# A change to a kernel

A Trainium2 kernel in raw Bass. Each change is traced through the code before it is run; then its result is given, and at the end why.

## The inputs

From the reference program:

~~~python
D_MODEL = 1024
BATCH = 1
SEQ = 128
DEPTH = 2
DEC_BATCH = 1
DEC_SEQ = 1024
PAST_LEN = 128
GRID_W = 64
HEAD_DIM = 64
ATT_HEADS = 8
ATT_KV_HEADS = 2
ATT_GROUP = ATT_HEADS // ATT_KV_HEADS
ATT_WIDTH = ATT_HEADS * HEAD_DIM
KV_WIDTH = ATT_KV_HEADS * HEAD_DIM
M_HEADS = 4
M_DIM = 64
M_WIDTH = M_HEADS * M_DIM
G_GROUPS = 4
G_WIDTH = D_MODEL - ATT_WIDTH - M_WIDTH
CHUNK = 128
Q_BLOCK = 128
D_FF = 4 * D_MODEL
ROPE_BASE = 10000.0
EPS = 1e-6
DEEPNORM_ALPHA = (2 * DEPTH) ** 0.25
DEEPNORM_BETA = (8 * DEPTH) ** -0.25
PROJ_SIZES = (ATT_WIDTH, KV_WIDTH, KV_WIDTH, M_WIDTH, M_WIDTH, M_WIDTH, M_WIDTH, 4 * M_HEADS, G_WIDTH, G_WIDTH)
PROJ_WIDTH = ATT_WIDTH + 2 * KV_WIDTH + 4 * M_WIDTH + 4 * M_HEADS + 2 * G_WIDTH
kernel_name = "hybrid_diffusion_prefix_step"
_drawn_inputs = setup_inputs
def setup_inputs(seed: int = 0) -> dict:
    key = jax.random.key(seed)
    ks = jax.random.split(key, 32)
    nrm = lambda k, shape, s: jax.random.normal(k, shape, jnp.float32) * s
    D = D_MODEL
    gate_off = jnp.array([0.0, 3.0, 0.0, 3.0], jnp.float32)[None, :, None]
    return {
        "x_prompt": nrm(ks[0], (BATCH, SEQ, D), 1.0),
        "x_sample": nrm(ks[1], (DEC_BATCH, DEC_SEQ, D), 1.0),
        "c": nrm(ks[2], (DEC_BATCH, D), 1.0),
        "cache_attn_k": nrm(ks[3], (DEC_BATCH, DEPTH, PAST_LEN, ATT_KV_HEADS, HEAD_DIM), 1.0),
        "cache_attn_v": nrm(ks[4], (DEC_BATCH, DEPTH, PAST_LEN, ATT_KV_HEADS, HEAD_DIM), 1.0),
        "state_mlstm_C": nrm(ks[5], (DEC_BATCH, DEPTH, 2, M_HEADS, M_DIM, M_DIM), 0.1),
        "state_mlstm_n": nrm(ks[6], (DEC_BATCH, DEPTH, 2, M_HEADS, M_DIM), 0.1),
        "state_mlstm_m": nrm(ks[7], (DEC_BATCH, DEPTH, 2, M_HEADS), 0.5),
        "c_ctx": nrm(ks[8], (D,), 1.0),
        "w_mod": nrm(ks[9], (DEPTH, D, 6 * D), 0.5 * D ** -0.5),
        "b_mod": nrm(ks[10], (DEPTH, 6 * D), 0.1),
        "w_in": nrm(ks[11], (DEPTH, D, PROJ_WIDTH), D ** -0.5),
        "q_norm_g": 1.0 + nrm(ks[12], (DEPTH, HEAD_DIM), 0.1),
        "k_norm_g": 1.0 + nrm(ks[13], (DEPTH, HEAD_DIM), 0.1),
        "mlstm_gate_b": gate_off + nrm(ks[14], (DEPTH, 4, M_HEADS), 0.3),
        "gmlp_ln_g": 1.0 + nrm(ks[15], (DEPTH, G_WIDTH), 0.1),
        "gmlp_ln_b": nrm(ks[16], (DEPTH, G_WIDTH), 0.02),
        "gmlp_ws": nrm(ks[17], (DEPTH, G_GROUPS, CHUNK, CHUNK), CHUNK ** -0.5),
        "gmlp_bs": 1.0 + nrm(ks[18], (DEPTH, G_GROUPS, CHUNK), 0.1),
        "w_out": nrm(ks[19], (DEPTH, D, D), DEEPNORM_BETA * D ** -0.5),
        "ln1_g": 1.0 + nrm(ks[20], (DEPTH, D), 0.1),
        "ln1_b": nrm(ks[21], (DEPTH, D), 0.02),
        "w_ff1": nrm(ks[22], (DEPTH, D, D_FF), D ** -0.5),
        "w_ff2": nrm(ks[23], (DEPTH, D_FF, D), DEEPNORM_BETA * D_FF ** -0.5),
        "ln2_g": 1.0 + nrm(ks[24], (DEPTH, D), 0.1),
        "ln2_b": nrm(ks[25], (DEPTH, D), 0.02),
    }
def setup_inputs(seed=0):
    import zlib
    import numpy as np
    out = dict(_drawn_inputs(seed))
    spreads = {}
    factors = {'cache_attn_k': 8.0,
     'cache_attn_v': 8.0,
     'state_mlstm_C': 8.0,
     'state_mlstm_n': 8.0,
     'state_mlstm_m': 8.0,
     'q_norm_g': 8.0,
     'gmlp_ln_g': 3.964,
     'gmlp_ln_b': 8.0,
     'gmlp_bs': 4.636}
    for name, (base, spread) in spreads.items():
        noise = np.random.default_rng([zlib.crc32(name.encode()), seed]).standard_normal(out[name].shape)
        drawn = base * np.exp(spread * noise) if base else spread * noise
        out[name] = jnp.asarray(drawn.astype(out[name].dtype))
    for name, factor in factors.items():
        out[name] = (out[name] * factor).astype(out[name].dtype)
    return out
~~~

## The kernel

This version passes the check below. Parts that the changes do not touch are left out, as marked.

~~~python
from contextlib import ExitStack
import numpy as np
import concourse.bass as bass
from concourse import mybir
ALU = mybir.AluOpType
ACT = mybir.ActivationFunctionType
AX = mybir.AxisListType
F32 = mybir.dt.float32
F32R = mybir.dt.float32r
P = 128
D = 1024
KT = D // P
SEQ = 128
DEC_SEQ = 1024
NS = DEC_SEQ // P
NT = NS + 1
TOK = NT * P
GRP = 3 * P
NL = 2
HD = 64
HQ, HKV = 8, 2
HG = HQ // HKV
MH = 4
FF = 4 * D
HC = 4 * P
NFF = FF // HC
W = 512
EPS = 1e-6
# ... lines 29 to 35 stand in the diff
G_IN, G_OUT, G_FF = 5, 2, 2 * NFF
GROUPS = G_IN + G_OUT + G_FF
RAW = 4
# ... lines 39 to 49 left out
START = 8
# ... lines 51 to 77 left out
C_ID, C_MF, C_MB, C_BM, C_SEL, C_SELP = 0, 128, 256, 384, 514, 514 + 8
# ... lines 79 to 125 left out
def build(nc, x_in, cond, w_mod, m_slots, b_mod, b_cols, w_slots, consts, rope, cache_k, cache_v, state0, row_in,
# ... lines 127 to 131 left out
    with ExitStack() as ctx:
        a_w = 16512
        a_b = a_w + (2 * SLOTS + RAW) * W * 4
        a_z = a_b + NT * ZW * 4
# ... lines 136 to 138 left out
        def region(start, end):
            free = [start]
            def place(name, shape, dt=F32, rows=P):
                t = nc.alloc_sbuf_tensor_at(name, [rows, *shape], dt, offset=free[0])
                free[0] += (int(np.prod(shape)) * 4 + 31) // 32 * 32
                assert free[0] <= end, (name, free[0] - end)
                return t
            return place
# ... lines 147 to 169 left out
        lnb2 = put("lnb2", [2, D])
# ... lines 171 to 179 left out
        gate2 = put("gate2", [2, D])
        lcol2 = put("lcol2", [2, KT])
        put = region(a_z, a_z + NT * W * 4)
        for m in (1, 2):
            f_hi[m], f_lo[m] = put(f"f_hi{m}", [TOK], F32R), put(f"f_lo{m}", [TOK], F32R)
        for m, o in enumerate((a_z + NT * W * 4, a_z, a_z + 2 * TOK * 4)):
            f_sq[m] = region(o + TOK * 4, o + 2 * TOK * 4)(f"f_sq{m}", [TOK])
        put = region(a_a, a_m)
        hi_f, lo_f = put("hi_f", [KT, TOK]), put("lo_f", [KT, TOK])
        put = region(a_a, a_m)
        put = region(a_a, a_m)
        hi = put("hi", [KT, TOK], F32R)
        lo = put("lo", [KT, TOK], F32R)
        put = region(a_z, a_a)
        r_r = put("r_r", [TOK], rows=ROWS)
# ... lines 195 to 200 stand in the diff
        wt = put("wt", [2, MH, P])
        wt2 = put("wt2", [2, MH, P])
        gt = region(a_z + 11456, a_wt2)("gt", [3, P])
        vext = put("vext", [MH, VE])
        kT = put("kT", [2, P])
        qbd = put("qbd", [2, 2, P])
        a_hn = a_wt2 + 2 * MH * P * 4 + 1056 + 1024 + 2048
        hn = put("hn", [2, MH, VE])
        hh = put("hh", [2, MH, HD])
        stg = put("stg", [2, W])
        selc = put("selc", [2 * MH])
        selr = put("selr", [2 * MH], F32R)
        mrow = put("mrow", [5, NT], rows=ROWS)
        dec = put("dec", [8, 2, 2])
        den = put("den", [2, 2, MH])
        wst = put("wst", [4, P])
        glnb = put("glnb", [2, 256])
        bst = put("bst", [4])
        gk = put("gk", [HD])
        put = region(a_hn, a_hn + 2080)
        selp = put("selp", [4, P])
        put = region(a_hn, a_hn + 4128)
        ktmp = put("ktmp", [5, HKV, HD])
# ... lines 224 to 240 left out
        ident = put("ident", [P])
# ... lines 242 to 258 left out
        lcol = put("lcol", [2, KT])
# ... lines 260 to 287 left out
        ps = ctx.enter_context(nc.psum_tensor("ps", [P, 8, 512], F32))
# ... lines 289 to 302 left out
        S = dict((n, sem(n)) for n in names)
        w_ld = [sem(f"w_ld{j}") for j in range(RAW)]
        x_ld = [sem(f"x_ld{j}") for j in range(3)]
        mod_w_ld = [sem(f"mod_w_ld{j}") for j in range(NCH)]
        y_st = [sem(f"y_st{j}") for j in range(3)]
        X_BANKS = ((3, 4), (5, 7))
        N_BANKS = ((0, 1), (2, 6))
        T_BANKS = ((4, 5), (6, 7))
        G_BANK, FIRST_BANK = (2, 5), (0, 3)
        def x_half(t, n):
            o = t * ZW + n * (ZW - W)
            return xr[:, o:o + W]
        def x_halves(n):
            return xr[:, 0:NT * ZW].rearrange("p (t c) -> p t c", c=ZW)[:, :, n * (ZW - W):n * (ZW - W) + W]
        def x_row(t):
            return xr[:, t * ZW:t * ZW + 2 * (ZW - W)].rearrange("p (a b) -> p a b", a=2)[:, :, 0:W]
        def key_rows(n):
            return slice(HD, P) if n % 2 and n < NT else slice(0, HD)
# ... lines 321 to 327 stand in the diff
            return xrr[:].rearrange("p (t c) -> p t c", c=ZW)[:, t0:t1, W:W + P]
        def hidden_lo(m, t0, t1):
            if m < 3:
                return f_lo[m][:, t0 * P:t1 * P].rearrange("p (a b) -> p a b", b=P)
            return xrr[:].rearrange("p (t c) -> p t c", c=ZW)[:, t0:t1, W + P:W + 2 * P]
        def hidden_sq(m, t0, t1):
            if m < 3:
                return f_sq[m][:, t0 * P:t1 * P].rearrange("p (a b) -> p a b", b=P)
            return xr[:, 0:NT * ZW].rearrange("p (t c) -> p t c", c=ZW)[:, t0:t1, W + P:W + 2 * P]
# ... lines 337 to 340 left out
        def w_row(ap, k):
            return ap[:, k].rearrange("p (a b) -> p a b", b=W)
        def own(eng):
            eng.sem_inc(S["passed"], 1)
# ... lines 345 to 355 left out
        def walk(eng, L, step, between=None, ahead=None):
# ... lines 357 to 383 left out
        def split_hi(act, L, g, prev, js=range(SLOTS)):
            for j in js:
                act.wait_ge(w_ld[j % RAW], landed("w", slot(L, g, j)))
                if prev and j < SLOTS - 1:
                    act.wait_ge(S["w_used"], START + (SLOTS - 1) * (L * GROUPS + g - 1) + j + 1)
                elif prev:
                    act.wait_ge(*prev)
                act.copy(w_hi[:, j, :], w_raw[:, j % RAW, :]).then_inc(S["w_hi_done"], 1)
        def split_lo(dve, L, g, js=range(SLOTS)):
            for j in js:
                dve.wait_ge(S["w_hi_done"], slot(L, g, j) + 1)
                dve.tensor_tensor(w_lo[:, j, :], w_raw[:, j % RAW, :], w_hi[:, j, :].bitcast(F32),
                                  ALU.subtract).then_inc(S["w_lo_done"], 1)
# ... lines 397 to 405 left out
        def _(sp):
            sp.dma_start(ident[:], consts[:, C_ID:C_ID + P]).then_inc(S["const_ld"], 16)
            sp.dma_start(maskt[:].rearrange("p a b -> p (a b)"), consts[:, C_MF:C_MF + 2 * P]).then_inc(S["const_ld"], 16)
# ... lines 409 to 415 left out
            for i, (kind, n) in enumerate(RING):
# ... lines 417 to 431 left out
                sp.dma_start(w_raw[:, i % RAW, :], src).then_inc(w_ld[i % RAW], 16)
        @block.gpsimd
        def _(pool):
# ... lines 435 to 447 left out
            def gates_out(m):
                l, c = m // (3 * NCH), m % NCH
                pool.wait_ge(S["mod_row"], m + 1)
                own(pool)
# ... lines 452 to 456 left out
            def deviation(n, t, first):
                r = rs[:, t:t + 1]
                pool.wait_ge(S["ln_sq"], n + 1)
                pool.tensor_scalar(r, r, 1.0 / D, EPS, ALU.mult, ALU.add)
                pool.drain()
                ins = pool.tensor_tensor(r, r, half[:, 0:1], ALU.pow)
                if first:
                    pool.drain()
# ... lines 465 to 488 stand in the diff
                pool.memset(vext[:], 1.0).then_inc(S["ml_zero"], 1)
# ... lines 490 to 494 left out
                own(pool)
                pool.dma_start(cs[:, 0], state0[L]).then_inc(S["cs_ld"], 16)
                pool.memset(cs[:, 9], 0.0).then_inc(S["ml_zero"], 1)
                def spill(s_, src, dst):
                    own(pool)
                    pool.dma_start(dst, src).then_inc(S["sp_out1" if s_ % 2 else "sp_out0"], 16)
                def states_out(d, h):
# ... lines 502 to 504 left out
                    if h == MH - 1:
                        pool.dma_start(m_out[L, d], mrow[32 * d:32 * d + MH, 3, NS:NT]).then_inc(S["st_out"], 16)
                for t in range(NT):
                    pool.wait_ge(S["kv_in"], NT * L + t + 1)
                    power(ss[:, t, HQ:HQ + HKV + 1]).then_inc(S["kv_rs"], 1)
# ... lines 510 to 520 left out
                for t in range(NT):
# ... lines 522 to 528 left out
                    if t == 2:
                        pool.wait_ge(S["m_num"], START + NT * L + 5)
                        pool.wait_ge(S["kv_out"], 32 * L + 32)
# ... lines 532 to 544 stand in the diff
                        pool.wait_ge(S["sp_out0"], 16 * (NT * L + 7))
                        pool.wait_ge(S["sp_out1"], 16 * (NT * L + 6))
                        own(pool)
                        pool.dma_start(zq[:, 0:4], zq_dram[0:4].rearrange("t p d -> p t d")).then_inc(S["zq_ld"], 16)
                        pool.dma_start(gq[:], qk_g[L]).then_inc(S["at_ld"], 16)
# ... lines 550 to 553 left out
                pool.tensor_copy(kst2[HD:P].rearrange("p a (b c) -> p (a b) c", c=P), spread(ones[HD:P], HKV * 10)).then_inc(S["k_ones"], 1)
                def residual_in():
                    if L:
                        for j in range(3):
                            pool.wait_ge(y_st[j], 16 * 3 * L)
                    pool.dma_start(x_halves(0), (y_out if L else x_in).rearrange("t p d -> p t d")[:, :, 0:W]).then_inc(S["xa_ld"], 16)
                    pool.wait_ge(S["mod_st"], stored(L))
                    for g in range(2):
                        for n in range(2):
                            pool.dma_start(gate[:, g, n * W:(n + 1) * W],
                                           gate_dram[L, 0, n, g].partition_broadcast(P)).then_inc(S["xa_ld"], 16)
# ... lines 565 to 597 left out
                pool.dma_start(x_halves(1), xin[:, :, W:D]).then_inc(S["xb_ld"], 16)
                for k in range(2):
                    pool.dma_start(lnb[:, k], ln_gb[L, k].partition_broadcast(P)).then_inc(S["xb_ld"], 16)
                for t in range(NT):
                    deviation(2 * NT * L + t, t, True)
                own(pool)
                pool.dma_start(lcol2[:], ln_cols[L][:, 2:4]).then_inc(S["lc2_ld"], 16)
                for g in range(2):
                    for n in range(2):
                        pool.dma_start(gate2[:, g, n * W:(n + 1) * W],
                                       gate_dram[L, 1, n, g].partition_broadcast(P)).then_inc(S["g2_ld"], 16)
                pool.wait_ge(S["xr_done"], NT * (L + 1))
                if L == 0:
                    pool.dma_start(rcon[:], row_in[1]).then_inc(S["row_ld"], 16)
                    pool.wait_ge(S["sc_st"], 16)
                    own(pool)
                    pool.dma_start(bcol[:].rearrange("p a b -> p (a b)"), b_cols).then_inc(S["bcol_ld"], 16)
                    pool.dma_start(scb[:].rearrange("p d c -> p (d c)"), sc_dram.partition_broadcast(P)).then_inc(S["scb_ld"], 16)
                    pool.wait_ge(S["gate_rows"], 1)
                    own(pool)
# ... lines 618 to 625 stand in the diff
                    pool.dma_start(y_out[t].rearrange("p (a b) -> p a b", b=W), x_row(t)).then_inc(y_st[t // 3], 16)
                for t in range(NT + 1):
                    if t < NT:
# ... lines 629 to 636 stand in the diff
        def _(act):
            for n in ("z_done", "ex_done", "r_done", "m_w", "o_cp", "sm_cp"):
# ... lines 639 to 641 left out
            act.copy(idr[:], ident[:])
            act.copy(mkr[:], maskt[:]).then_inc(S["mk_done"], 1)
            def hi_of(t, src, count):
                act.wait_ge(S["hf_done"], START + count + 1)
                act.copy(hi[:, :, bass.ds(t * P, P)], src.rearrange("p (k c) -> p k c", c=P)).then_inc(S["hi_done"], 1)
# ... lines 647 to 650 left out
            def modulated_next(L, t):
                n, u = 2 * NT * (L + 1) + t, t % 2
                act.wait_ge(S["xT_ps"], n + 1)
                for kt in range(KT // 2, KT):
                    act.activation(lo_row(t)[:, kt], ps[:, N_BANKS[u][1], (kt % 4) * P:(kt % 4 + 1) * P], ACT.Identity,
                                   bias=mixed(0, kt, int(t < NS)), scale=mixed(1, kt, int(t < NS)))
                act.drain()
                act.wait_ge(S["hf_done"], START + n + 1)
                act.copy(hi[:, :, t * P:(t + 1) * P], lo_row(t)).then_inc(S["hi_done"], 1)
            def modulated(L, t):
                n, u = 2 * NT * L + NT + t, t % 2
                act.wait_ge(S["xT_ps"], n + 1)
# ... lines 663 to 668 left out
            def z_tile(L, c, t, dst, src):
                act.wait_ge(S["z_ps"], START + 45 * L + 9 * c + t + 1)
                act.copy(dst, src).then_inc(S["z_done"], 1)
            def values_m(L, n, done):
                act.copy(vexts[n % 2][:, :, 0:HD], z[:, n, ZVM:ZVM + 256].rearrange("p (h e) -> p h e", e=HD)).then_inc(S[done], 1)
# ... lines 674 to 691 left out
            def weights(L, n, d):
# ... lines 693 to 697 left out
                else:
                    act.wait_ge(S["m_fin"], START + N - 1)
                    act.activation(ogs[n % 2][:], z[:, n, ZOM:ZOM + 256], ACT.Exp, scale=-1.0).then_inc(S["m_og"], 1)
# ... lines 701 to 705 left out
            for L in range(NL):
                def modulated_first(t):
                    u = t % 3
                    act.wait_ge(S["xT_ps"], t + 1)
# ... lines 710 to 715 left out
                if not L:
                    split_hi(act, 0, 0, None, range(RAW))
                    act.wait_ge(S["mod_col"], NCH)
                    modulated_first(0)
                    split_hi(act, 0, 0, None, range(RAW, SLOTS))
                    modulated_first(1)
                    modulated_first(2)
                def gate_rows(g):
                    if g == 2:
                        act.wait_ge(S["ml_ld"], 32 * L + 32)
# ... lines 726 to 732 stand in the diff
                                   bias=rcon[:, 1:2]).then_inc(S["gr_done"], 1)
                def turn(c, js=range(SLOTS)):
                    split_hi(act, L, c + 1, (S["z_ps"], START + 45 * L + 9 * c + 9), js)
# ... lines 736 to 743 stand in the diff
                        act.wait_ge(S["gt_zero"], 1)
                    if t > 2:
                        act.wait_ge(S["gt_tp"], NT * L + t - 2)
                    four = lambda ap, n: ap.rearrange("p (a b c) -> p a b c", a=2, b=2, c=n)[:, :, :, 0:MH]
                    act.copy(four(gt[:, t % 3], 32), four(ps[:, bank, 256:256 + 4 * MH], MH)).then_inc(S["gt_done"], 1)
                    z_tile(L, 0, t, z[:, t, ZUG:ZUG + 256], ps[:, bank, 0:256])
# ... lines 750 to 756 left out
                    act.drain()
                    act.activation(r_b[:], r_b[:], ACT.Ln, bias=1.0).then_inc(S["act_row"], 1)
# ... lines 759 to 764 stand in the diff
                        log_rows()
                    if t == 4:
# ... lines 767 to 770 left out
                        act.activation(r_d[:], r_d[:], ACT.Exp, scale=-1.0)
                        act.activation(mrow[:, 4], mrow[:, 4], ACT.Exp).then_inc(S["act_row"], 1)
# ... lines 773 to 779 stand in the diff
                    if s_ == NT - 1:
# ... lines 781 to 790 left out
                    z_tile(L, 3 + s_ // NT, t, stg[:, s_ % 2], ps[:, bank, :])
# ... lines 792 to 854 left out
                def normal1(t, n_=0):
                    act.wait_ge(S["ln_rstd"], 2 * NT * L + n_ + t + 1)
                    act.activation(x_row(t), x_row(t), ACT.Identity, bias=nbias[:, t:t + 1], scale=rs[:, t:t + 1]).then_inc(S["xn_done"], 1)
# ... lines 858 to 868 left out
                def hidden(i, b):
# ... lines 870 to 873 left out
                    act.activation(f, ps[:, b % 3, 0:GRP].rearrange("p (a b) -> p a b", b=P), ACT.Relu).then_inc(S["r_done"], 1)
# ... lines 875 to 881 left out
                def chunk(i):
# ... lines 883 to 887 left out
                    split_hi(act, L, 2 * i + 8, (S["h_ps"], START + 12 * (NFF * L + i) + 12), range(RAW, SLOTS))
                    hidden(i, 11)
                for i in range(NFF - 1):
                    chunk(i)
                    split_hi(act, L, 2 * i + 9, (S["f_ps"], START + 18 * (NFF * L + i) + 18))
                if L < NL - 1:
                    act.wait_ge(S["gate_tp"], 1)
                    act.wait_ge(S["mod_st"], stored(0))
                    own(act)
                    act.copy(modr[0:32, :], ps[0:32, 6, 0:P]).then_inc(S["gate_rows"], 1)
                chunk(NFF - 1)
                def squares2(t):
                    n = 2 * NT * L + NT + t
                    squares(n, t, x_row(t).rearrange("p a (b c) -> p a b c", c=P),
# ... lines 902 to 919 stand in the diff
        def _(dve):
            dve.memset(modr[:], 0.0)
            for n in ("hf_done", "u_done", "m_qk", "m_sw", "m_fin", "k_lo",
                      "mx_done", "oy_done", "q_lo_done", "y_lo", "xr_half", "flo_done", "f_acc"):
# ... lines 924 to 963 left out
            def modulate1(L, t):
                n, u = 2 * NT * L + t, t % 3
                dve.wait_ge(S["xT_ps"], n + 1)
# ... lines 967 to 971 left out
            def low(n, t, src):
                c = slice(t * P, (t + 1) * P)
                dve.wait_ge(S["hi_done"], n + 1)
                dve.tensor_tensor(lo[:, :, c], src.rearrange("p (k c) -> p k c", c=P),
                                  hi[:, :, c].bitcast(F32), ALU.subtract).then_inc(S["h_done"], 1)
            def b2(ap, n):
                return ap.unsqueeze(len(ap.shape)).broadcast_to([*ap.shape, n])
            def negated_mean(t, a, b):
                dve.drain()
                dve.tensor_scalar(nmean[:, t:t + 1], a, b, -1.0 / D, ALU.add, ALU.mult).then_inc(S["ln_mu"], 1)
            def normal(n, t, x, weights, done):
                dve.wait_ge(S["ln_sq"], n + 1)
                dve.scalar_tensor_tensor(x, x, nmean[:, t:t + 1], w_row(weights, 0), ALU.add, ALU.mult)
                dve.drain()
                dve.wait_ge(S["ln_rstd"], n + 1)
                dve.scalar_tensor_tensor(x, x, rs[:, t:t + 1], w_row(weights, 1), ALU.mult, ALU.add).then_inc(done, 1)
            def modulate2(L, t):
                n, u = 2 * NT * L + NT + t, t % 2
                dve.wait_ge(S["xT_ps"], n + 1)
                dve.wait_ge(S["h_done"], START + n - 1)
                for kt in range(KT // 2):
# ... lines 993 to 998 stand in the diff
                    modulate1(L, t)
                    if t:
                        low(2 * NT * L + t - 1, t - 1, hf[:, (t - 1) % 3])
                    else:
                        split_lo(dve, 0, 0, range(RAW, SLOTS))
# ... lines 1004 to 1009 left out
                def modulation(c, part):
                    for i in Z_CHUNKS.get(c, ())[part:part + 1] if L == 0 else ():
                        mod_rows(NCH + i, 3)
# ... lines 1013 to 1018 stand in the diff
                dve.memset(r_d[:], 0.0)
# ... lines 1020 to 1026 left out
                F, Bk = slice(0, MH), slice(32, 32 + MH)
# ... lines 1028 to 1120 left out
                def keys_normed(t):
                    k, v = stg[:, t % 2, 0:P].rearrange("p (a b) -> p a b", b=HD), stg[:, t % 2, 2 * P:W]
                    if t == 0:
                        dve.wait_ge(S["gm_ld"], 64 * L + 64)
# ... lines 1125 to 1129 left out
                    dve.tensor_tensor(k, k, spread(gk[:], HKV), ALU.mult).then_inc(S["gm_vn"], 1)
# ... lines 1131 to 1145 left out
                def keys_turned(t0, t1):
                    m_ = t1 - t0
                    k = z[:, t0:t1, 0:P].rearrange("p a (b c) -> p a b c", c=HD)
                    for v in range(HKV):
# ... lines 1150 to 1159 stand in the diff
                def weighted(n, between=None):
                    N = NT * L + n
# ... lines 1162 to 1224 left out
                for s_ in range(2 * NT):
# ... lines 1226 to 1235 left out
                    if s_ == 14:
                        dve.wait_ge(S["kva_ld"], 48 * (L + 1))
                        keys_turned(0, 5)
                    if s_ == 16:
                        dve.wait_ge(S["kvb_ld"], 32 * (L + 1))
# ... lines 1241 to 1277 left out
                def queries(t, g, parts=range(3)):
# ... lines 1279 to 1286 left out
                    elif 2 in parts:
                        dve.tensor_copy(qd[:, o:o + HG], qn[:, 0:HG * HD].rearrange("p (a b) -> p a b", b=HD).unsqueeze(2)
                                        .broadcast_to([P, HG, 2, HD])).then_inc(S["qd_done"], 1)
# ... lines 1290 to 1353 left out
                walk(dve, L, step, lambda js: split_lo(dve, L, 5, js), lambda: dve.wait_ge(S["zq_rest"], 16 * L + 16))
# ... lines 1355 to 1398 left out
                def weighted1(t):
                    dve.wait_ge(S["xT_ps"], 2 * NT * L + NT + t + 1)
                    dve.scalar_tensor_tensor(x_row(t), x_row(t), ALPHA, w_row(lnb, 0), ALU.mult, ALU.mult)
                    dve.drain()
                    dve.scalar_tensor_tensor(x_row(t), w_row(lnb, 1), ALPHA, x_row(t), ALU.mult, ALU.add).then_inc(S["xr_done"], 1)
# ... lines 1404 to 1429 left out
                def summed(i, s_, by_halves):
                    n = 18 * (NFF * L + i) + s_
                    t, h_ = output_blocks(by_halves)[s_]
                    dve.wait_ge(S["f_ps"], START + n + 1)
                    if not i and not s_:
                        dve.wait_ge(S["g2_ld"], 64 * (L + 1))
                    a, f = x_half(t, h_), ps[:, 3 + s_ % 3, :]
                    dve.tensor_tensor(f, f, gate2[:, int(t < NS), h_ * W:(h_ + 1) * W], ALU.mult)
                    dve.drain()
                    if i < NFF - 1:
                        dve.tensor_tensor(a, a, f, ALU.add).then_inc(S["f_acc"], 1)
                    else:
                        dve.scalar_tensor_tensor(a, a, 1.0, f, ALU.mult, ALU.add, accum_out=mv[:, t, h_:h_ + 1]).then_inc(S["f_acc"], 1)
# ... lines 1443 to 1488 left out
                for i in range(NFF - 1):
# ... lines 1490 to 1493 left out
                    for b in range(14, 17):
                        summed(i, b, True)
                    split_lo(dve, L, 2 * i + 9, range(RAW, SLOTS))
                    summed(i, 17, True)
                    dve.drain()
                chunk(NFF - 1)
                def modulate_next(t):
                    n, u = 2 * NT * (L + 1) + t, t % 2
                    dve.wait_ge(S["xT_ps"], n + 1)
                    for kt in range(KT // 2):
                        ins = dve.tensor_scalar(lo_row(t)[:, kt], ps[:, N_BANKS[u][0], kt * P:(kt + 1) * P],
                                                mixed(1, kt, int(t < NS)), mixed(0, kt, int(t < NS)), ALU.mult, ALU.add)
                    ins.then_inc(S["hf_done"], 1)
                def low_next(t):
# ... lines 1508 to 1539 stand in the diff
                    modulate_next(7)
# ... lines 1541 to 1548 stand in the diff
            for n in ("mod_ps", "u_ps", "m_tp", "m_D", "m_S", "m_num", "z_ps", "f_ps", "h_ps", "o_out", "s_ps", "pv_done", "ot_ps", "w_used"):
                if n != "mod_ps":
# ... lines 1551 to 1553 left out
            own(pe)
            def mod_slots(m, ks, bank):
# ... lines 1556 to 1558 left out
                for k in ks:
# ... lines 1560 to 1562 left out
                    else:
                        n = m * KT + k
                        src = w_raw[:, AT["m", n] % RAW]
                        pe.wait_ge(w_ld[AT["m", n] % RAW], landed("m", n))
# ... lines 1567 to 1570 left out
            def mod_turn(m, bank, at=0):
# ... lines 1572 to 1575 left out
                pe.transpose(ps[:, bank, at:at + 98], modr[0:98, :], ident[0:98, 0:98]).then_inc(S["mod_tp"], 1)
# ... lines 1577 to 1579 left out
            def product(out, a_hi, a_lo, b_hi, b_lo, first, last, used=None):
# ... lines 1581 to 1584 left out
                return pe.matmul(out, a_lo, b_hi, start=False, stop=last)
            def dense(L, g, t, bank, cols_, wait_w, last_tile, done):
                out = ps[:, bank, 0:cols_]
                a = slice(t * P, (t + 1) * P)
                for k in range(KT):
                    if wait_w:
                        pe.wait_ge(S["w_lo_done"], slot(L, g, k) + 1)
# ... lines 1592 to 1597 stand in the diff
                        pe.wait_ge(x_ld[t // 3], 16)
                    if t == 1:
                        pe.wait_ge(S["mod_col"], NCH)
                    if t > 1:
                        pe.wait_ge(S["hi_done"], t - 1)
                    for k in range(KT):
                        mm = pe.transpose(ps[:, T_BANKS[t % 2][k // 4], (k % 4) * P:(k % 4 + 1) * P], acc[:, t, k * P:(k + 1) * P], ident[:])
                    mm.then_inc(S["xT_ps"], 1)
                def gates_row(t):
# ... lines 1607 to 1609 left out
                    pe.transpose(ps[:, G_BANK[L], t % 3 * P:(t % 3 + 1) * P], gt[:, t % 3], ident[:]).then_inc(S["gt_tp"], 1)
# ... lines 1611 to 1613 left out
                else:
                    pe.wait_ge(S["f_acc"], START + 18 * NFF * L)
# ... lines 1616 to 1631 left out
                def rows_T():
# ... lines 1633 to 1638 left out
                    pe.wait_ge(S["ml_ld"], 32 * L + 32)
# ... lines 1640 to 1687 left out
                def gmlp(t):
                    pe.wait_ge(S["gm_vn"], NT * L + t + 1)
                    pe.wait_ge(S["gm_done"], NT * L + t)
                    for g in range(4):
                        mm = pe.matmul(ps[:, 0, g * HD:(g + 1) * HD], wst[:, g], stg[:, t % 2, 2 * P + g * HD:2 * P + (g + 1) * HD],
                                       start=True, stop=True)
                    mm.then_inc(S["gm_ps"], 1)
                for c in range(G_IN):
                    for t in range(NT):
# ... lines 1697 to 1703 left out
                            pe.wait_ge(S["h_done"], START + 2 * NT * L + t + 1)
                        pe.wait_ge(S["z_done"], START + 45 * L + x - (1 if s_ < 1 or s_ > NT + 2 else 0))
# ... lines 1706 to 1711 stand in the diff
                            if t in (2, 4, 6):
                                mod_turn(NCH + t // 2 - 1, 3, GRP)
# ... lines 1714 to 1878 left out
                def x_turned(t):
                    pe.wait_ge(S["xn_done"], 2 * NT * L + t + 1)
                    pe.wait_ge(S["hi_done"], 2 * NT * L + NT + t - 1)
                    for k in range(KT):
                        mm = pe.transpose(ps[:, X_BANKS[t % 2][k // 4], (k % 4) * P:(k % 4 + 1) * P], x_half(t, k // 4)[:, (k % 4) * P:(k % 4 + 1) * P], ident[:])
                    mm.then_inc(S["xT_ps"], 1)
# ... lines 1885 to 1901 left out
                def first_product(i):
                    if not i:
                        pe.wait_ge(S["xr_half"], START + 18 * L + 18)
                    for j, (m, g, ks) in enumerate(hidden_blocks() if i else first_blocks()):
# ... lines 1906 to 1914 left out
                        if ks[0] == 0:
                            pe.wait_ge(S["r_done"], START + n - 2)
# ... lines 1917 to 1925 left out
                def second_product(i, by_halves):
                    order = output_blocks(by_halves)
                    for s_, (t, hf_) in enumerate(order):
                        n = 18 * (NFF * L + i) + s_
                        if s_ in (0, 6, 12):
                            pe.wait_ge(S["flo_done"], START + 12 * (NFF * L + i) + 10 + s_ // 6)
                        pe.wait_ge(S["f_acc"], START + n - 2)
# ... lines 1933 to 1940 left out
                                         m == 0, m == 3, S["w_used"] if freed else None)
# ... lines 1942 to 1954 stand in the diff
                    pe.transpose(ps[0:32, 6, 0:P], gcol[:].rearrange("p j g c -> p (j g c)"), ident[:]).then_inc(S["gate_tp"], 1)
                for i in range(NFF):
                    if i == NFF - 1 and L < NL - 1:
                        gates_turned()
                    first_product(i)
# ... lines 1960 to 1966 stand in the diff
def layout(x_prompt, x_sample, c, cache_attn_k, cache_attn_v, state_mlstm_C, state_mlstm_n, state_mlstm_m,
# ... lines 1968 to 1972 left out
    out["x_in"] = np.concatenate([a["x_sample"].reshape(NS, P, D), a["x_prompt"].reshape(1, P, D)])
    out["cond"] = np.stack([a["c_ctx"].reshape(KT, P), a["c"].reshape(KT, P)], -1).transpose(1, 0, 2)
    wm = a["w_mod"].reshape(NL, KT, P, 12, NCH, P)[:, :, :, np.array(HALVES)].transpose(0, 3, 5, 1, 2, 4, 6)
# ... lines 1976 to 2022 left out
    def rows(v):
# ... lines 2024 to 2046 left out
~~~

## The check

Each version is built for the chip and then run in the instruction-level simulator with its race detector on. The run must end, and the outputs must be finite and agree with the reference within bounds. A version can fail by a data race, a semaphore race, a deadlock, NaN or inf, wrong values, a read of memory that it has not written, or a refusal by the build. The simulator fills memory that was never written with NaN and refuses most reads of bytes that still belong to an earlier tile.

## Change 1, to the kernel above

~~~diff
--- before.py
+++ after.py
@@ -29,7 +29,7 @@
 M_SCALE = HD ** -0.5
 ALPHA = (2 * NL) ** 0.25
 NEG = -1e30
-ZQM, ZKM, ZVM, ZOM, ZUG = 0, 256, 512, 768, 1024
+ZQM, ZKM, ZUG, ZVM, ZOM = 0, 256, 512, 768, 1024
 ZW = 1280
 ZQ, ZK, ZV = 0, 0, 128
 SLOTS = 8
@@ -195,6 +195,7 @@
         r_d = put("r_d", [TOK], rows=ROWS)
         r_b = put("r_b", [TOK], rows=ROWS)
         r_m = put("r_m", [TOK], rows=ROWS)
+        lnb0 = region(a_z, a_z + 2 * D * 4)("lnb0", [2, D])
         put = region(a_z, a_a)
         cs = put("cs", [NSLOT, 2, 2, VE])
         a_wt2 = a_z + 11456 + 2 * MH * P * 4
@@ -321,7 +322,7 @@
         def keys_of(t):
             return z[:, t, 0:P] if t < NS else z[:, 0, 2 * P:3 * P]
         def rope_of(t, which):
-            return z[:, t, W + which * HD:W + (which + 1) * HD]
+            return z[:, t, ZVM + which * HD:ZVM + (which + 1) * HD]
         def hidden_hi(m, t0, t1):
             if m < 3:
                 return f_hi[m][:, t0 * P:t1 * P].rearrange("p (a b) -> p a b", b=P)
@@ -465,24 +466,21 @@
                     ins = pool.tensor_tensor(nbias[:, t:t + 1], r, nmean[:, t:t + 1], ALU.mult)
                 ins.then_inc(S["ln_rstd"], 1)
             for L in range(NL):
+                def constants_in(l):
+                    pool.dma_start(selc[:], consts[:, C_SEL:C_SEL + 2 * MH]).then_inc(S["ml_ld"], 16)
+                    pool.dma_start(selp[:], consts[:, C_SELP:C_SELP + 4 * P].rearrange("p (a b) -> p a b", b=P)).then_inc(S["ml_ld"], 16)
+                    pool.dma_start(wst[:], ws_t[l]).then_inc(S["gm_ld"], 16)
+                    pool.dma_start(bst[:], bs_t[l]).then_inc(S["gm_ld"], 16)
+                    pool.dma_start(glnb[:], gln[l]).then_inc(S["gm_ld"], 16)
+                    pool.dma_start(gk[:], qk_g[l][:, 1]).then_inc(S["gm_ld"], 16)
+                    pool.dma_start(lcol[:], ln_cols[l][:, 0:2]).then_inc(S["lc_ld"], 16)
                 if not L:
                     pool.dma_start(rcon[:], row_in[0]).then_inc(S["row_ld"], 16)
                     pool.wait_ge(S["mod_ps"], NCH * KT)
                     pool.drain()
                     own(pool)
-                else:
-                    pool.wait_ge(S["f_acc"], START + 18 * NFF * L)
-                    pool.wait_ge(S["xT_ps"], 2 * NT * L + NT)
-                    own(pool)
-                if not L:
                     pool.memset(gt[:], 0.0).then_inc(S["gt_zero"], 1)
-                pool.dma_start(selc[:], consts[:, C_SEL:C_SEL + 2 * MH]).then_inc(S["ml_ld"], 16)
-                pool.dma_start(selp[:], consts[:, C_SELP:C_SELP + 4 * P].rearrange("p (a b) -> p a b", b=P)).then_inc(S["ml_ld"], 16)
-                pool.dma_start(wst[:], ws_t[L]).then_inc(S["gm_ld"], 16)
-                pool.dma_start(bst[:], bs_t[L]).then_inc(S["gm_ld"], 16)
-                pool.dma_start(glnb[:], gln[L]).then_inc(S["gm_ld"], 16)
-                pool.dma_start(gk[:], qk_g[L][:, 1]).then_inc(S["gm_ld"], 16)
-                pool.dma_start(lcol[:], ln_cols[L][:, 0:2]).then_inc(S["lc_ld"], 16)
+                    constants_in(0)
                 if L == 0:
                     pool.tensor_scalar(one_r[:], ones[:], 1.0 / HD, None, ALU.mult)
                 pool.memset(qbd[:], 0.0).then_inc(S["ml_zero"], 1)
@@ -532,13 +530,13 @@
                         own(pool)
                         pool.dma_start(z[:, 0:5, 0:2 * P], zk_dram[0:5].rearrange("t p d -> p t d")).then_inc(S["kva_ld"], 16)
                         pool.dma_start(z[:, 0, 2 * P:4 * P], zk_dram[NS]).then_inc(S["kva_ld"], 16)
-                        pool.dma_start(z[:, 0:5, W:W + 2 * HD], rope[:, 0:5].rearrange("p t a b -> p t (a b)")).then_inc(S["kva_ld"], 16)
+                        pool.dma_start(z[:, 0:5, ZVM:ZVM + 2 * HD], rope[:, 0:5].rearrange("p t a b -> p t (a b)")).then_inc(S["kva_ld"], 16)
                     if t == 6:
                         pool.wait_ge(S["m_tp"], START + NT * L + NS)
                         pool.wait_ge(S["m_st"], NT * L + NS)
                         own(pool)
                         pool.dma_start(z[:, 5:NS, 0:2 * P], zk_dram[5:NS].rearrange("t p d -> p t d")).then_inc(S["kvb_ld"], 16)
-                        pool.dma_start(z[:, 5:NS, W:W + 2 * HD], rope[:, 5:NS].rearrange("p t a b -> p t (a b)")).then_inc(S["kvb_ld"], 16)
+                        pool.dma_start(z[:, 5:NS, ZVM:ZVM + 2 * HD], rope[:, 5:NS].rearrange("p t a b -> p t (a b)")).then_inc(S["kvb_ld"], 16)
                     if t == NS - 1:
                         pool.wait_ge(S["m_num"], START + NT * L + NS)
                         pool.wait_ge(S["m_fin"], START + NT * L + NS)
@@ -618,8 +616,11 @@
                     pool.dma_start(gate_dram[1].rearrange("k n g (c p) -> (k n g c) p", p=P), modr[0:32, :]).then_inc(S["mod_st"], 16)
                     pool.wait_ge(S["mod_used"], (CHUNKS - M_ROWS) * 4)
                 own(pool)
-                for k in range(2):
-                    pool.dma_start(lnb2[:, k], ln_gb[L, 2 + k].partition_broadcast(P)).then_inc(S["ln_ld"], 16)
+                def weights_in(rows):
+                    for k in range(2):
+                        pool.dma_start(rows[:, k], ln_gb[L, 2 + k].partition_broadcast(P)).then_inc(S["ln_ld"], 16)
+                if L == NL - 1:
+                    weights_in(lnb2)
                 def store2(t):
                     pool.wait_ge(S["y_rdy"], NT * L + t + 1)
                     own(pool)
@@ -629,8 +630,16 @@
                         deviation(2 * NT * L + NT + t, t, L < NL - 1)
                     if t > 0 and L == NL - 1:
                         store2(t - 1)
-                for t in range(NT) if L < NL - 1 else ():
-                    store2(t)
+                if L < NL - 1:
+                    pool.wait_ge(S["f_ps"], START + 18 * NFF * (L + 1))
+                    own(pool)
+                    weights_in(lnb0)
+                    pool.wait_ge(S["f_acc"], START + 18 * NFF * (L + 1))
+                    pool.wait_ge(S["xT_ps"], 2 * NT * (L + 1) + NT)
+                    own(pool)
+                    constants_in(L + 1)
+                    for t in range(NT):
+                        store2(t)
             for j in range(3):
                 pool.wait_ge(y_st[j], 16 * 3 * NL)
         @block.scalar
@@ -726,7 +735,6 @@
                         act.copy(selr[:], selc[:])
                     if g == 0:
                         act.wait_ge(S["row_ld"], 16 * L + 16)
-                        act.wait_ge(S["y_rdy"], NT * L)
                     act.wait_ge(S["gt_tp"], NT * L + 3 * g + 3)
                     act.activation(ri[:, g * GRP:(g + 1) * GRP], ps[0:ROWS, G_BANK[L], 0:GRP], ACT.Identity, bias=rcon[:, 0:1])
                     act.activation(rf[:, g * GRP:(g + 1) * GRP], ps[64:64 + ROWS, G_BANK[L], 0:GRP], ACT.Identity,
@@ -736,8 +744,6 @@
                 for t in range(NT):
                     if t == NT - 1:
                         turn(0)
-                    if L and t % 3 == 0:
-                        act.wait_ge(y_st[t // 3], 16 * 3 * L)
                     bank = FIRST_BANK[L] + t % 2
                     act.wait_ge(S["z_ps"], START + 45 * L + t + 1)
                     if not L and t == 0:
@@ -759,6 +765,8 @@
                 for t in range(NT):
                     if t == NT - 1:
                         turn(1)
+                    if L and t % 3 == 0:
+                        act.wait_ge(y_st[t // 3], 16 * 3 * L)
                     z_tile(L, 1, t, z[:, t, 0:W], ps[:, (1 + t) % 2, :])
                     if t == 0:
                         gate_rows(2)
@@ -773,7 +781,7 @@
                 for t in range(NT):
                     if t == NT - 1:
                         turn(2)
-                    z_tile(L, 2, t, z[:, t, W:2 * W], ps[:, t % 2, :])
+                    z_tile(L, 2, t, z[:, t, ZVM:ZVM + W], ps[:, t % 2, :])
                     states_v(L, t)
                 for s_ in range(2 * NT):
                     t = s_ % NT
@@ -902,18 +910,22 @@
                             hi_f[:, :, t * P:(t + 1) * P].rearrange("p (a b) c -> p a b c", b=4))
                 if L < NL - 1:
                     act.wait_ge(S["mc_done"], 2 * L + 2)
+                last_f = (S["f_ps"], START + 18 * NFF * (L + 1))
                 for t in range(NT):
+                    if L < NL - 1 and t == NT - 1:
+                        split_hi(act, L, 2 * NFF + 7, last_f, range(RAW))
+                        normal1(t - 1, NT)
+                        modulated_next(L, 5)
                     squares2(t)
-                    if L < NL - 1:
+                    if L < NL - 1 and t < NT - 1:
                         if t:
                             normal1(t - 1, NT)
                         if t >= 3:
                             modulated_next(L, t - 3)
                 if L < NL - 1:
-                    split_hi(act, L, 2 * NFF + 7, (S["f_ps"], START + 18 * NFF * (L + 1)), range(RAW))
+                    modulated_next(L, 6)
+                    split_hi(act, L, 2 * NFF + 7, last_f, range(RAW, SLOTS))
                     normal1(NT - 1, NT)
-                    modulated_next(L, 6)
-                    split_hi(act, L, 2 * NFF + 7, (S["f_ps"], START + 18 * NFF * (L + 1)), range(RAW, SLOTS))
                     modulated_next(L, 7)
                     modulated_next(L, 8)
         @block.vector
@@ -993,6 +1005,13 @@
                     ins = dve.tensor_scalar(hf2[:, u, kt * P:(kt + 1) * P], ps[:, X_BANKS[u][0], kt * P:(kt + 1) * P],
                                             mixed(1, kt, int(t < NS)), mixed(0, kt, int(t < NS)), ALU.mult, ALU.add)
                 ins.then_inc(S["hf_done"], 1)
+            def rows_weighted(t):
+                if t == 0:
+                    dve.wait_ge(S["ln_ld"], 32)
+                dve.wait_ge(S["xT_ps"], 2 * NT + t + 1)
+                dve.tensor_tensor(x_row(t), x_row(t), w_row(lnb0, 0), ALU.mult)
+                dve.drain()
+                dve.tensor_tensor(x_row(t), x_row(t), w_row(lnb0, 1), ALU.add).then_inc(S["y_rdy"], 1)
             for L in range(NL):
                 dve.drain()
                 for t in range(NT) if not L else ():
@@ -1013,6 +1032,8 @@
                         if kind_of(NCH + i) < 2:
                             mod_columns(NCH + i, 2)
                 split_lo(dve, L, 1)
+                for t in range(6, NT) if L else ():
+                    rows_weighted(t)
                 dve.wait_ge(S["gr_done"], 3 * L + 3)
                 dve.scalar_tensor_tensor(r_b[:], rf[:], -1.0, rf[:], ALU.mult, ALU.max).then_inc(S["abs_row"], 1)
                 dve.memset(r_r[:], 1.0)
@@ -1150,10 +1171,10 @@
                         for r in range(2):
                             h_ = slice(r * HD // 2, (r + 1) * HD // 2)
                             k4, d4, s4 = (ap[:, :, h_].rearrange("p a (b c) -> p a b c", b=2)
-                                          for ap in (k[:, :, v], ktmp[:, 0:m_, v], z[:, t0:t1, W + HD:W + 2 * HD]))
+                                          for ap in (k[:, :, v], ktmp[:, 0:m_, v], z[:, t0:t1, ZVM + HD:ZVM + 2 * HD]))
                             dve.tensor_tensor(d4, k4[:, :, ::-1, :], s4, ALU.mult)
                     dve.drain()
-                    dve.tensor_tensor(k, k, z[:, t0:t1, W:W + HD].unsqueeze(2).broadcast_to([P, m_, HKV, HD]), ALU.mult)
+                    dve.tensor_tensor(k, k, z[:, t0:t1, ZVM:ZVM + HD].unsqueeze(2).broadcast_to([P, m_, HKV, HD]), ALU.mult)
                     dve.drain()
                     dve.tensor_tensor(k, k, ktmp[:, 0:m_], ALU.add).then_inc(S["kd_done"], 1)
                     dve.drain()
@@ -1508,32 +1529,28 @@
                     dve.wait_ge(S["hi_done"], 2 * NT * (L + 1) + t + 1)
                     dve.tensor_tensor(lo[:, :, t * P:(t + 1) * P], lo_row(t), hi[:, :, t * P:(t + 1) * P].bitcast(F32),
                                       ALU.subtract).then_inc(S["h_done"], 1)
-                def weighted2(t):
-                    dve.wait_ge(S["xT_ps"], 2 * NT * (L + 1) + t + 1)
-                    dve.tensor_tensor(x_row(t), x_row(t), w_row(lnb2, 0), ALU.mult)
-                    dve.drain()
-                    dve.tensor_tensor(x_row(t), x_row(t), w_row(lnb2, 1), ALU.add).then_inc(S["y_rdy"], 1)
                 last = L == NL - 1
                 if not last:
                     dve.drain()
                     mixed_columns(lcol2, "lc2_ld", 0)
-                dve.wait_ge(S["ln_ld"], 32 * (L + 1))
+                if last:
+                    dve.wait_ge(S["ln_ld"], 32 * (L + 1))
                 for t in range(NT):
-                    for n in range(2):
-                        summed(NFF - 1, 2 * t + n, False)
+                    summed(NFF - 1, 2 * t, False)
+                    if not last and t == NT - 1:
+                        split_lo(dve, L, 2 * NFF + 7, range(RAW))
+                    summed(NFF - 1, 2 * t + 1, False)
                     negated_mean(t, mv[:, t, 0:1], mv[:, t, 1:2])
                     if last and t:
                         normal(2 * NT * L + NT + t - 1, t - 1, x_row(t - 1), lnb2, S["y_rdy"])
                     if not last and t >= 4:
                         low_next(t - 4)
-                        weighted2(t - 4)
                     if not last and t >= 3:
                         modulate_next(t - 3)
                 if last:
                     normal(2 * NT * L + NT + NS, NS, x_row(NS), lnb2, S["y_rdy"])
                 else:
                     low_next(5)
-                    split_lo(dve, L, 2 * NFF + 7, range(RAW))
                     modulate_next(6)
                     split_lo(dve, L, 2 * NFF + 7, range(RAW, SLOTS))
                     low_next(6)
@@ -1541,8 +1558,8 @@
                     low_next(7)
                     modulate_next(8)
                     low_next(8)
-                    for t in range(5, NT):
-                        weighted2(t)
+                    for t in range(6):
+                        rows_weighted(t)
                     dve.drain()
         @block.tensor
         def _(pe):
@@ -1592,6 +1609,13 @@
                     mm = product(out, hi[:, k, a], lo[:, k, a], w_hi[:, k, 0:cols_], w_lo[:, k, 0:cols_],
                                  k == 0, k == KT - 1, S["w_used"] if last_tile and k else None)
                 mm.then_inc(done, 1)
+            def next_turned(t):
+                pe.wait_ge(S["xn_done"], NT + t + 1)
+                pe.wait_ge(S["r_done"], START + 12 * NFF)
+                pe.wait_ge(S["hi_done"], 2 * NT + t - 1)
+                for k in range(KT):
+                    mm = pe.transpose(ps[:, N_BANKS[t % 2][k // 4], (k % 4) * P:(k % 4 + 1) * P], x_half(t, k // 4)[:, (k % 4) * P:(k % 4 + 1) * P], ident[:])
+                mm.then_inc(S["xT_ps"], 1)
             for L in range(NL):
                 def first_turned(t):
                     if t % 3 == 0:
@@ -1706,6 +1730,8 @@
                         if s_ == NT + 2:
                             pe.wait_ge(S["gm_done"], NT * (L + 1))
                         dense(L, c, t, bank, W if c else 256 + 4 * MH, t == 0, t == NT - 1, S["z_ps"])
+                        if L and x == 1:
+                            next_turned(8)
                         if 1 <= x <= NT:
                             gates_row(x - 1)
                         if not (L or c):
@@ -1942,13 +1968,6 @@
                         mm.then_inc(S["f_ps"], 1)
                         if not by_halves and L < NL - 1 and t >= 2 and hf_:
                             next_turned(t - 2)
-                def next_turned(t):
-                    pe.wait_ge(S["xn_done"], 2 * NT * L + NT + t + 1)
-                    pe.wait_ge(S["r_done"], START + 12 * NFF * (L + 1))
-                    pe.wait_ge(S["hi_done"], 2 * NT * (L + 1) + t - 1)
-                    for k in range(KT):
-                        mm = pe.transpose(ps[:, N_BANKS[t % 2][k // 4], (k % 4) * P:(k % 4 + 1) * P], x_half(t, k // 4)[:, (k % 4) * P:(k % 4 + 1) * P], ident[:])
-                    mm.then_inc(S["xT_ps"], 1)
                 def gates_turned():
                     pe.wait_ge(S["mod_gate"], NCH)
                     own(pe)
@@ -1960,7 +1979,6 @@
                     second_product(i, i < NFF - 1)
                 if L < NL - 1:
                     next_turned(7)
-                    next_turned(8)
 _INS = ["x_in", "cond", "w_mod", "m_slots", "b_mod", "b_cols", "w_slots", "consts", "rope", "cache_k", "cache_v", "state0", "row_in",
         "qk_g", "gln", "ws_t", "bs_t", "ln_gb", "ln_cols"]
 _OUTS = [(NT, P, D), (NL, P, P), (NL, P, P), (NL, 2, MH, HD, HD), (NL, 2, MH, HD, 1), (NL, 2, MH, 1)]
~~~

### Trace

1. Hunks in order.
 - Offsets: ZUG moves to 512, ZVM to 768, ZOM to 1024.
 - `lnb0`: a new 8192-byte tile at a_z.
 - `rope_of`, two pool rope loads and `keys_turned`: columns W become ZVM.
 - Pool: `constants_in(l)` is called for l=0 at the start and for l=1 at the end of layer 0, behind f_acc and xT_ps. `weights_in` fills lnb2 (last layer) or lnb0 (layer 0, behind f_ps).
 - ACT: `gate_rows` loses its y_rdy wait. The y_st waits move from c=0 to c=1. z_tile c=2 writes at ZVM. The `range(RAW)` half of the last `split_hi` group goes before `squares2(8)`.
 - DVE: `rows_weighted` replaces `weighted2`, with tiles 0..5 at the end of layer 0 and 6..8 in layer 1. `split_lo(range(RAW))` goes between the last two `summed`.
 - PE: `next_turned` is hoisted with layer-0 constants, and `next_turned(8)` goes after dense x == 1 of layer 1.

2. Columns. `x_half` gives x columns 0:512 and 768:1280 of each 1280-wide row, so the gap is 512:768. ZUG now fills exactly that gap. Does c=0 in layer 1 still overwrite x before it is stored? Row t writes `z[:, t, ZUG:ZUG+256]`, 512:768, so it shares no byte with `x_row(t)`. The gap's earlier tenants are hidden blocks with m >= 3 (512:640 hi, 640:768 lo and sq). PE reads them in second_product, and ACT waits on layer 1's z_ps, raised by later PE matmuls. TensorE matmuls complete in program order, so those reads are over.

3. c=1 writes 0:512 and c=2 writes 768:1280, both over x. `if L and t % 3 == 0: act.wait_ge(y_st[t // 3], 16 * 3 * L)` stands before the c=1 write: 48 for tiles 0..2 at t=0, 3..5 at t=3, 6..8 at t=6. Three stores of 16 make 48, a full count for each. All nine stores have landed before c=2.

4. Rope at 768:896. It takes over the bytes of ZVM, as it did at the old offset, so the load's waits on m_num, m_tp and m_st still concern the same old contents. The reads `rope_of` and `keys_turned` are renamed alike. These bytes now lie in x half 1, however. Can `pool.dma_start(x_halves(1), ...)` land before the last query has read its rope? That DMA's waits are in left-out lines. It comes after `residual_in`, immediately ahead of the layer norm's `deviation` calls, hence late. Nothing printed shows a failure, and this remains the main unseen point.

5. lnb0 against its neighbours at a_z (bytes 0:8192). f_hi[1], f_lo[1] and f_sq[1] lie there, as do r_r (0:4608), r_d (4608:9216) and cs (0:11440). The load waits `S["f_ps"], START + 18 * NFF * (L + 1)`, so PE has finished with the f tiles; ACT's and DVE's uses precede through fhi_done and flo_done. gt begins at 11456 and r_b at 9216, both outside. `rows_weighted(0)` waits ln_ld 32: two DMAs of 16. The last layer adds 32, matching 32*(L+1) = 64.

6. Who overwrites lnb0 in layer 1 before tiles 6..8 are weighted? Pool's `cs[:, 0]` load comes after all nine `store2`, and store 8 waits y_rdy 9. DVE's memsets of r_r and r_d follow `rows_weighted(8)` on the same strict-FIFO engine, with an r_b operation and a gr_done wait in between. They write after reads, and no result is consumed stale. ACT's r_d exponent follows DVE's work on the rows.

7. The removed y_rdy wait in gate_rows. ri and rf are not among the four printed rows at a_z. In layer 0 lnb2 is now neither loaded nor read, so its old reader is gone. ACT has also passed `modulated_next(8)`, whose hf_done wait covers DVE's last modulate. Their placement is left out, and the printed lines give no remaining reader.

8. Tail of layer 0, for deadlock. ACT at t=8 waits for `w_used` up to PE's block 17. PE's s_=17 needs f_acc START+18*NFF-3, i.e. blocks through 14, which DVE did at t=7. Before s_=16 PE runs `next_turned(5)`: xn_done 15 and hi_done 22, met by ACT's t=6 trip (normal1(5), modulated_next(3)). DVE at t=8 runs block 16, then split_lo(0..3), fed by ACT's split_hi, which w_used releases; then block 17 and the mean, low_next(4), modulate_next(5). ACT's normal1(7), modulated_next(5) and squares2(8) follow with everything supplied. PE's `next_turned(6)` needs hi_done 23, from ACT's t=7 trip, and `next_turned(7)` needs 24 and xn_done 17. Closed.

9. `next_turned(8)` in layer 1. Dense x=0,1 need split_lo(4..7) and h_done for tiles 0 and 1; DVE gives the former after modulate_next(6), the latter earlier. It waits xn_done 18 (normal1(8), before modulated_next(7)) and hi_done 25 (modulated_next(6)). It precedes gates_row(0), the first step that needs ACT's layer-1 work, so ACT reaches modulated_next(8) without a cycle.

10. Its PSUM banks are `N_BANKS[0]`, 0 and 1. Dense c=0 uses 3 and 4, and the gates use 5. Does c=1, in banks 1 and 0, meet modulate(8) still reading? Dense c=0 for t=8 waits for `low_next(8)`'s h_done, which follows both readers through hi_done. Tile 6's readers of banks 0 and 1 are covered by hi_done 25. No bank conflict.

11. Pool across the boundary. constants_in(1) waits xT_ps 18+9 = 27, met by next_turned(8), and precedes the stores, so ml_ld 64 for gate_rows(2) and lc_ld come without y_rdy. Stores 6..8 need rows_weighted after split_lo group 1. That needs ACT's turn(0) at t=8 of c=0, before any y_st wait. y_st[2] at c=1, t=6 needs only that. gr_done 6 stands after rows_weighted, so no loop closes.

12. rows_weighted(t) waits xT_ps 18+t+1, so the in-place write follows PE's read, and normal1's write precedes through xn_done. A drain separates its two operations. Tiles 0..5 plus 6..8 give y_rdy 1..9 in store order.

13. Weighing. No printed line gives a fault. The riskiest new access is `rows_weighted` reading lnb0 in a_z during layer 1; pool's nine y_rdy waits and DVE queue order close it. The rope against `x_halves(1)` is undecided by left-out waits, and would be a race if uncovered. The forecast is a pass.

Verdict before the run: it passes the check (chance of passing: 73 in 100).

### Result

The version failed with a data race.

~~~text
RaceCondition: Single-core race (core 0)
WRITE(r_r_84) without proper synchronization with prior op READ(lnb0_88) which is DVE instruction #1825, but this WRITE is only synchronized with DVE instructions through #1824.
Prior Instruction I-9482 : DVE TensorTensor out=[dt.float32@xr_60_set+10240:[[11776, 128], [768, 2], [1, 512]]] in=[dt.float32@xr_60_set+10240:[[11776, 128], [768, 2], [1, 512]], dt.float32@lnb0_88_set+1024:[[2048, 128], [1, 1024]]] op=AluOpType.add  update:S[y_rdy]++1
Current Instruction I-9485 : DVE Memset out=[dt.float32@r_r_84_set:[[1152, 36], [1, 1152]]] mode=Const constant=1065353216 
~~~

## Trying a fix

The prior instruction is DVE #1825, the add in `rows_weighted(8)`: `xr` offset 10240 is 8 * 1280, and `lnb0` offset 1024 is its second row, bytes 4096:8192 from a_z. The current one is `dve.memset(r_r[:], 1.0)`, on bytes 0:4608 of 36 partitions, so 4096:4608 overlap. It is ordered only after #1824. The new loop over tiles 6..8 puts this read in layer 1. The `gr_done` wait concerns ACT, and the `r_b` operation completes nothing earlier. Step 6 took queue order for completion. A repair must make DVE finish the read before the memset. A drain directly after the loop does so, and also covers `r_d`, bytes 4608:9216, the same slip. Tiles 0..5 already end in a drain.

~~~diff
--- before.py
+++ after.py
@@ -1035,4 +1035,6 @@
                 for t in range(6, NT) if L else ():
                     rows_weighted(t)
+                if L:
+                    dve.drain()
                 dve.wait_ge(S["gr_done"], 3 * L + 3)
                 dve.scalar_tensor_tensor(r_b[:], rf[:], -1.0, rf[:], ALU.mult, ALU.max).then_inc(S["abs_row"], 1)
~~~

The drain completes every `lnb0` read before `r_r` and `r_d` are set. It waits for DVE's own work only and alters no count, so no deadlock should come from it. Pool's `cs` load stays behind nine `y_rdy` increments. What remains is a second fault that the first hid: the rope loads at ZVM against second-half x, or early `constants_in(1)` over tiles placed in left-out lines. Those keep the chance below certainty, but a pass is likelier. Chance of passing: 83 in 100.

The patched version passed the check.

The run confirms that the drain after tiles 6 to 8 closes the reported race and that no second fault fails the check; the patched version was not run on a chip. It cures the fault for the checker and keeps the whole change. It gives up only the overlap of the last add with the `r_b` operation. A drain just before `dve.memset(r_r[:], 1.0)` should serve too, but was not tested.

## Why change 1 failed

The message decides the rule: an overwrite by a DVE instruction behind an earlier DVE instruction's read needs a drain or a wait that shows the read complete, and queue order on DVE does not count. The drain inside `rows_weighted` stands before the add, so it covers the multiply and what came before it, but not the add.

Before the change, `weighted2` read `lnb2`, and a `dve.drain()` followed its last calls at the end of layer 0.

Harm on a chip is unclear. The Trainium skill's VectorE page measures stale read-after-write, which one intervening operation removes, and the `r_b` operation intervenes here. That measurement is not of an overwrite behind a read, so harm looks unlikely but is not run.

The trace in hindsight. Step 6 went wrong. It named the right buffers and order, then closed with "on the same strict-FIFO engine" and "They write after reads, and no result is consumed stale." It assumed that issue order on DVE orders a later write behind an earlier read. The Trainium skill's VectorE page warns that the per-operation flush is not a data fence.

The printed code showed the gap: `rows_weighted` drains between its two operations but not after the second, while the calls for tiles 0 to 5 are followed by `dve.drain()`. The `gr_done` wait cited there is on increments by ACT, and nothing printed makes it confirm the add.

Step 12 stopped at the drain within one call, and step 13 repeated step 6's closure. Step 5's byte ranges for `r_r` and `r_d` were right and already gave the overlap with `lnb0`. The rope question that step 13 left open raised no fault when the patched version ran.

To carry over. When a change moves reads of a tile that shares bytes with others to just before code on the same engine that overwrites those bytes, find the drain or completion wait after the last read. On DVE, a drain before that read, or queue order alone, does not satisfy this checker.
